# A change to a kernel

A Trainium2 kernel in raw Bass for eight cores. Each change is traced through the code before it is run; then its result is given, and at the end why.

## The inputs

From the reference program:

~~~python
D_MODEL = 1024
BATCH = 1
SEQ = 1024
DEPTH = 2
N_MIXERS = 4
HEAD_DIM = 64
N_HEADS = D_MODEL // HEAD_DIM
D_FF = 4 * D_MODEL
Q_BLOCK = 128
ROPE_THETA = 500000.0
ROT_DIM = HEAD_DIM // 4
RMS_EPS = 1e-6
NEG_INF = -1e30
FORCE_SCORE = 1e9
POOL_WINDOWS = (2, 4, 8, 16)
POOL_GROUP = D_MODEL // len(POOL_WINDOWS)
CONV_WIDTH = 3
NSA_KV_HEADS = 4
NSA_GROUP = N_HEADS // NSA_KV_HEADS
CMP_BLOCK = 32
CMP_STRIDE = 16
SLC_BLOCK = 64
SLC_TOPK = 16
WIN = 512
CMP_HIDDEN = 256
kernel_name = "hybrid_fox_pool_conv_nsa_trunk"
~~~

The reference program's inputs, by name, type and shape, before any split over the cores:

~~~text
x: float32 [1, 1024, 1024]
positions: int32 [1024]
l0_norm_mix: float32 [1024]
l0_fox_w_qkv: float32 [1024, 3072]
l0_fox_w_f: float32 [1024, 16]
l0_fox_b_f: float32 [16]
l0_fox_w_o: float32 [1024, 1024]
l0_norm_mlp: float32 [1024]
l0_mlp_w1: float32 [1024, 4096]
l0_mlp_w2: float32 [4096, 1024]
l1_norm_mix: float32 [1024]
l1_pool_w: float32 [4, 256, 256]
l1_pool_scale: float32 [1024]
l1_norm_mlp: float32 [1024]
l1_mlp_w1: float32 [1024, 4096]
l1_mlp_w2: float32 [4096, 1024]
l2_norm_mix: float32 [1024]
l2_conv_w_in: float32 [1024, 3072]
l2_conv_w: float32 [3, 1024]
l2_conv_w_out: float32 [1024, 1024]
l2_norm_mlp: float32 [1024]
l2_mlp_w1: float32 [1024, 4096]
l2_mlp_w2: float32 [4096, 1024]
l3_norm_mix: float32 [1024]
l3_nsa_w_in: float32 [1024, 2608]
l3_nsa_cmp_pe_k: float32 [32, 64]
l3_nsa_cmp_w1_k: float32 [2048, 256]
l3_nsa_cmp_w2_k: float32 [256, 64]
l3_nsa_cmp_pe_v: float32 [32, 64]
l3_nsa_cmp_w1_v: float32 [2048, 256]
l3_nsa_cmp_w2_v: float32 [256, 64]
l3_nsa_w_o: float32 [1024, 1024]
l3_norm_mlp: float32 [1024]
l3_mlp_w1: float32 [1024, 4096]
l3_mlp_w2: float32 [4096, 1024]
final_norm: float32 [1024]
~~~

## The kernel

This version passes the check below. Parts that the changes do not touch are left out, as marked.

~~~python
from contextlib import ExitStack
import itertools
import numpy as np
import concourse.bass as bass
from concourse import mybir
F32 = mybir.dt.float32
F32R = mybir.dt.float32r
ACT = mybir.ActivationFunctionType
ALU = mybir.AluOpType
CORES = 8
T = 1024
D = 1024
P = 128
KD = D // P
HEADS = 16
HD = 64
PAIRS = HEADS // 2
FF = 4096
NF = FF // P
WINDOWS = (2, 4, 8, 16)
HALO = max(WINDOWS)
OWN = T // CORES
QN = OWN + HALO
Q2 = 2 * QN
FIRST_Q = T - QN
NT = T // P
HALF = 512
V_WIDTHS = (384, 384, 256)
V_FIRST = (0, 3, 6)
V_BEHIND = 2
VG = V_WIDTHS[0] + HEADS
V0_ORDER = (4, 5, 6, 7, 0, 1, 2, 3)
X_PIECES = [(0, HALF, HALF + 2 * P), (0, HALF + 2 * P, T), (0, 0, HALF), (1, HALF, T), (1, 0, HALF)]
X_PIECES += [(k, 0, T) for k in range(2, KD)]
FIRST_PIECES = 3
X_LANDED = [sum(b - a for k2, a, b in X_PIECES[:n] if k2 == k) for n, (k, _, _) in enumerate(X_PIECES)]
SCALE = HD ** -0.5
EPS = 1e-6
NEG = -1e30
KB = 1024
ARENA = 206 * KB
RING_A, RING_B = 5, 16
SQ_BUFS = 3
STAT_BEHIND = 0
SPLIT_AHEAD = 14
STAT_AT = 14
O_EARLY = 2
O_AHEAD = 5
O_LAST = 4
GROUP = HALF // P
STACK = (slice(0, HALO), slice(32, 32 + HALO), slice(64, 64 + HALO))
STACKED = STACK[2].stop
GROUPS = NF // GROUP
FIRST_GROUPS = 3
KPAIRS = KD // 2
POOL_AT = 6
POOL_EARLY = 1
POOL_BEFORE_STAT = 2
WINDOWS_AHEAD = 4
IDLE_FIRST, IDLE_POOL = 3, 1
FIRST_LIMIT = 8
FIRST_AHEAD = 2
UP1_AHEAD = 15
TAIL_AHEAD = 8
# ... lines 65 to 85 left out
UNITS = unit_order()
U = {name: n for n, name in enumerate(UNITS)}
FIRST_B = U["o", 0]
PLAIN = ("o", "up0", "dn0")
SPLITS = list(itertools.accumulate(int(name[0] not in PLAIN) for name in UNITS))
UP1_ORDER = [name for name in UNITS if name[0] == "up1"]
def build(nc, weights, w_vg, x_t, x_own, b_f, gains, pool_scale, key_cols, mask, tri_in, ident_in, band_in, band_halo_in,
          gain_out, out):
    ctx = ExitStack()
    with ctx:
        def sem(name):
            return ctx.enter_context(nc.semaphore(name))
        base = (nc.sbuf_base + 31) // 32 * 32
        ctx.enter_context(nc.sbuf_tensor("arena", [P, ARENA // 4], F32))
        def at(name, shape, dt, off):
            return nc.alloc_sbuf_tensor_at(name, shape, dt, offset=base + off)
        ident = at("ident", [P, P], F32, 0)
        ones = at("ones", [P, P], F32, 1024)
# ... lines 104 to 116 left out
        GT = NT * HEADS
# ... lines 118 to 121 left out
        XG = 16 * KB
        xg = at("x_gain_parts", [P, 2 * KD * T], F32R, XG)
        VK = 80 * KB
        v_sb = [at(f"values{g}", [P, NT * n], F32, VK + off) for g, (n, off) in enumerate(zip(V_WIDTHS, (0, 20 * KB, 0)))]
        k_sb = at("keys", [P, T], F32, VK + 16 * KB)
        sq_x = [at(f"x_squares{i}", [P, T], F32, VK + 16 * KB + 4 * KB * i) for i in range(SQ_BUFS)]
        sq_sum = at("x_squares_sum", [P, T], F32, VK + 28 * KB)
        RA = 112 * KB
        LP = 144 * KB
# ... lines 131 to 136 left out
        OT = 180 * KB
        o_sb = at("attn_out", [P, PAIRS * QN], F32, OT)
        HT = 189 * KB
        q_sb = [at(f"queries{i}", [P, QN], F32, HT + 576 * i) for i in range(2)]
        SC = HT + 4608
        sum_tmp = [at(f"sum_tmp{i}", [P, NT * Q2 // 2], F32, off) for i, off in enumerate((SC, OT + 4608))]
        max_all = at("max_all", [P, Q2], F32, SC + 4608)
        rstd_row = at("rstd_row", [P, QN], F32, SC + 5760)
        row_inv = at("row_inv", [P, QN], F32, SC + 7488)
        q_half = at("q_half", [P, QN], F32, SC + 8640)
        diag = at("rstd_diagonals", [P, 2 * P], F32, SC)
# ... lines 148 to 169 left out
        def ring_slot(n, off):
            return (at(f"w_raw{n}", [P, 1024], F32, off), at(f"w_lo{n}", [P, 1024], F32R, off),
                    at(f"w_hi{n}", [P, 1024], F32R, off + 4 * KB))
        A_PLACES = [RA + 8 * KB * i for i in range(4)] + [LP + 27648]
# ... lines 174 to 176 left out
        def place_a(u):
            return (u + 2) % RING_A
# ... lines 179 to 184 left out
        def slot_of(u):
            if u < 2:
                return slot_first[u]
            return ring_a[place_a(u)] if u < FIRST_B else ring_b[(u - FIRST_B) % RING_B]
        ps = ctx.enter_context(nc.psum_tensor("acc", [P, 8 * HALF], F32))
        def bank(b, n=HALF):
            return ps[:, b * HALF:b * HALF + n]
# ... lines 192 to 205 left out
        diag_done, row_full, row_done = sem("diag_done"), sem("row_full"), sem("row_done")
        gate_step, gate_act = sem("gate_step"), sem("gate_act")
        col_full, ncol_done = sem("col_full"), sem("ncol_done")
        proj_full = sem("proj_full")
        v_done = sem("v_done")
        scale_done, k_done = sem("scale_done"), sem("k_done")
        q_half_done, q_step = sem("q_half_done"), sem("q_step")
        s_full, s_used, idle_ready = sem("s_full"), sem("s_used"), sem("idle_ready")
        max_step, max_done, sub_done, exp_done = sem("max_step"), sem("max_done"), sem("sub_done"), sem("exp_done")
        sum_step, sum_full, inv_done = sem("sum_step"), sem("sum_full"), sem("inv_done")
        pv_full, o_done = sem("pv_full"), sem("o_done")
# ... lines 217 to 231 left out
        y_out = [sem(f"y_out{i}") for i in range(2)]
        block = ctx.enter_context(nc.Block())
        proj = [("v", 0, t) for t in V0_ORDER] + [("k", 0, 0), ("q", 0), ("k", 0, 1)]
        for p in range(PAIRS - 1):
            proj += [("k", p + 1, 0), ("q", p + 1), ("k", p + 1, 1)]
            if p == V_BEHIND:
                proj += [("v", 1, t) for t in range(NT)]
        proj += [("v", 2, t) for t in range(NT)]
        PROJ = {name: n for n, name in enumerate(proj)}
        K1_BANK, COL_BANK = 7, 6
        LATER_V_BANKS = (4, 5, 0, 1, 2, 3, 4, 5)
        V_PAIR = {1: V_BEHIND, 2: PAIRS - 1}
        proj_banks = list(V0_ORDER)
        for name in proj[NT:]:
            if name[0] == "k" and name[2]:
                proj_banks.append(K1_BANK)
            elif name[0] == "v":
                proj_banks.append(LATER_V_BANKS[name[2]])
            else:
                proj_banks.append(9 - next(b for b in reversed(proj_banks) if b in (4, 5)))
        def proj_bank(n):
            return proj_banks[n]
        PV_BANKS = [6] * (PAIRS - 1) + [4]
        SUM_BANKS = [proj_bank(PROJ["q", p + 2]) for p in range(PAIRS - 2)] + [6, 5]
        def score_psum(t, half):
            return bank(t // 2 % 2 * 2 + half)[:, t % 2 * QN:(t % 2 + 1) * QN]
        def sum_psum(p):
            return bank(SUM_BANKS[p])[:, Q2:Q2 + QN]
        O_BANKS, DN0_BANKS = tuple(range(KD)), (6, 7)
        O_STAT_BANK, DN0_STAT_BANKS, POOL_STAT_BANK = 7, (4, 5), 5
        def z_psum(g):
            return bank(g)[:, 0:2 * P], bank(g)[0:HALO, 2 * P:4 * P]
        def pooled_psum(j):
            return bank(4 + j % 4, P)
        BAND_HALVES = [slice(i * 2 * OWN, (i + 1) * 2 * OWN) for i in range(2)]
        SS = VG + 16
        def xr_cols(j, first=0):
            return slice(j * QN + first, (j + 1) * QN)
        def tokens3(a, n, j0, j1, c0, c1):
            return a[:, :].rearrange("p (k n) -> p k n", n=n)[:, j0:j1, c0:c1]
        def up_banks(i):
            v = ps[:, 2 * (i % 3) * HALF:(2 * (i % 3) + 2) * HALF].rearrange("p (b n) -> p b n", n=HALF)
            return v[:, :, 0:QN]
# ... lines 275 to 309 left out
        LIMIT = split_limits()
        @block.sync
        def _(sp):
            def load_unit(u):
                if u < FIRST_B:
                    if u >= RING_A + 2:
                        sp.wait_ge(*used(u - RING_A))
                    elif u == 1:
                        sp.wait_ge(sq_done, KD - 1)
                        sp.wait_ge(xg_lo, len(X_PIECES) - 1)
                    elif u:
                        sp.wait_ge(proj_full, NT)
                    s = w_in_first[u] if u < 2 else w_in_a[place_a(u)]
                else:
                    b = u - FIRST_B
                    if b < 2:
                        sp.wait_ge(*used(a_left[b]))
                    elif b == 2:
                        sp.wait_ge(pv_full, V_FIRST[2])
                    elif b == 3:
                        sp.wait_ge(s_full, NT // 2 * PAIRS)
                    elif b < RING_B - 2:
                        sp.wait_ge(proj_full, len(proj))
                    elif b < RING_B:
                        sp.wait_ge(pv_full, PAIRS)
                    else:
                        sp.wait_ge(*used(u - RING_B))
                    s = w_in_b[b % RING_B]
                sp.dma_start(slot_of(u)[0][:, :], weights[u]).then_inc(s, 16)
            for n, (k, c0, c1) in enumerate(X_PIECES):
                c = slice(k * VG, (k + 1) * VG)
                if k and X_PIECES[n - 1][0] < k:
                    sp.dma_start(vg_raw[:, c], w_vg[k]).then_inc(vg_in[k], 16)
                piece = x_t[P * (k * T + X_LANDED[n]):P * (k * T + X_LANDED[n] + c1 - c0)]
                sp.dma_start(x_stage[k][:, c0:c1], piece.rearrange("(p t) -> p t", p=P)).then_inc(x_in[n], 16)
                if n == 0:
                    sp.dma_start(vg_raw[:, c], w_vg[k]).then_inc(vg_in[k], 16)
            load_unit(0)
            sp.dma_start(ident[:, :], ident_in).then_inc(ident_s, 16)
            sp.dma_start(mask_sb[:, :], mask).then_inc(mask_s, 16)
            sp.dma_start(bf_sb[:, :], b_f.to_broadcast([P, HEADS])).then_inc(bf_s, 16)
            sp.dma_start(keys_sb[:, :], key_cols).then_inc(keys_s, 16)
            sp.dma_start(tri[:, :], tri_in).then_inc(tri_s, 16)
            sp.dma_start(pscale_sb[:, :], pool_scale).then_inc(pscale_s, 16)
            sp.dma_start(band[:, :], band_in).then_inc(band_s, 16)
            sp.dma_start(band_halo[:, :], band_halo_in).then_inc(band_halo_s, 16)
            for u in range(1, RING_A):
                load_unit(u)
            for u in range(RING_A, len(UNITS)):
                load_unit(u)
                if u == RING_A + 1:
                    sp.wait_ge(ncol_done, 1)
                    sp.dma_start(xr[:, :], x_own).then_inc(xr_s, 16)
                if u == U["up1", FIRST_GROUPS, 0]:
                    sp.wait_ge(dn0_full, KD)
                    sp.dma_start(gain_row[:, :], gain_out.to_broadcast([P, D])).then_inc(gout_s, 16)
            for i in range(2):
                sp.wait_ge(y_done[i], 1)
                sp.dma_start(out[:, i * HALF:(i + 1) * HALF], y_nat[:, i * HALF:(i + 1) * HALF]).then_inc(y_out[i], 16)
            for i in range(2):
                sp.wait_ge(y_out[i], 16)
        @block.gpsimd
        def _(gp):
            gp.memset(ones[:, :], 1.0).then_inc(consts_ready, 1)
            gp.memset(idle_in[:, :], 1.0).then_inc(idle_ready, 1)
            gp.memset(gate_e[:, 0:HEADS], 0.0).then_inc(e_zeroed, 1)
            for p in range(PAIRS):
                gp.wait_ge(max_step, 3 * p + 3)
                gp.partition_all_reduce(max_all[:, :], max_tmp[p % 2][:, 0:Q2], P, bass.bass_isa.ReduceOp.max).then_inc(max_done, 1)
            n = KD * QN
            gp.wait_ge(x1_step, KD)
# ... lines 381 to 399 left out
        def split_wait(eng, u):
            if u < 2:
                eng.wait_ge(w_in_first[u], 16)
            elif u < FIRST_B:
                eng.wait_ge(w_in_a[place_a(u)], 16 * len(range(2, u + 1)[::-RING_A]))
            else:
                b = u - FIRST_B
                eng.wait_ge(w_in_b[b % RING_B], 16 * (b // RING_B + 1))
        @block.scalar
        def _(act):
            split_at = [0]
            def split_until(n):
                for u in range(split_at[0], min(n, len(UNITS))):
                    split_at[0] = u + 1
                    if UNITS[u][0] in PLAIN:
                        continue
                    raw, _, hi = slot_of(u)
                    split_wait(act, u)
                    act.activation(hi[:, :], raw[:, :], ACT.Copy).then_inc(w_hi, 1)
            def root(i, n, ms, rt):
                act.wait_ge(ms_done, i + 1)
                act.activation(rt[:, 0:n], ms[:, 0:n], ACT.Sqrt).then_inc(rt_done, 1)
            def v_part(q, t):
                n = PROJ["v", q, t]
                act.wait_ge(proj_full, n + 1)
                if q == 0:
                    act.wait_ge(gate_step, 1 if t >= 4 else 2)
                elif q == 2 and t == 0:
                    act.wait_ge(pv_full, V_FIRST[1])
                w = V_WIDTHS[q]
                act.activation(v_sb[q][:, t * w:(t + 1) * w], bank(proj_bank(n), w), ACT.Copy,
                               scale=rstd_col[:, t:t + 1]).then_inc(v_done, 1)
            def k_part(p, c):
                n = PROJ["k", p, c]
                act.wait_ge(proj_full, n + 1)
                act.activation(k_sb[:, c * HALF:(c + 1) * HALF], bank(proj_bank(n)), ACT.Copy).then_inc(k_done, 1)
            def q_halves(p):
                n = PROJ["q", p]
                act.wait_ge(proj_full, n + 1)
                if p:
                    act.wait_ge(q_step, 2 * p - 1)
                act.activation(q_half[:, :], ps[:, proj_bank(n) * HALF + QN:proj_bank(n) * HALF + Q2], ACT.Copy).then_inc(q_half_done, 1)
            act.dma_start(gain_sb[:, :], gains).then_inc(gains_s, 16)
            act.wait_ge(consts_ready, 1)
            act.activation(fin[:, 6:7], ones[:, 0:1], ACT.Sqrt).then_inc(consts_ready, 1)
            act.wait_ge(gains_s, 16)
            def weights_hi(k):
                c = slice(k * VG, (k + 1) * VG)
                act.wait_ge(vg_in[k], 16)
                act.activation(vg_hi[:, c], vg_raw[:, c], ACT.Copy).then_inc(vg_hi_done, 1)
            def squares(k):
                if k >= SQ_BUFS:
                    act.wait_ge(sq_added, max(1, k - SQ_BUFS))
                act.activation(sq_x[k % SQ_BUFS][:, :], x_stage[k][:, :], ACT.Square).then_inc(sq_done, 1)
            for n, (k, c0, c1) in enumerate(X_PIECES):
                if k and X_PIECES[n - 1][0] < k:
                    weights_hi(k)
                act.wait_ge(x_in[n], 16)
                act.activation(xg[:, k * T + c0:k * T + c1], x_stage[k][:, c0:c1], ACT.Copy, scale=gain_sb[:, k:k + 1]).then_inc(xg_hi, 1)
                if n == 0:
                    weights_hi(0)
# ... lines 461 to 466 left out
            for t in V0_ORDER:
                v_part(0, t)
            act.wait_ge(gate_step, 3)
            act.activation(gate_l[:, :], gate_z[:, :], ACT.Abs).then_inc(gate_act, 1)
            act.wait_ge(gate_act, 1)
            act.activation(gate_l[:, :], gate_l[:, :], ACT.Exp, scale=-1.0).then_inc(gate_act, 1)
            act.wait_ge(gate_act, 2)
            act.activation(gate_l[:, :], gate_l[:, :], ACT.Ln, bias=1.0).then_inc(gate_act, 1)
            act.wait_ge(row_full, 1)
            act.activation(rstd_row[:, :], bank(6)[:, 2 * P - QN:2 * P], ACT.Copy).then_inc(row_done, 1)
            k_part(0, 0)
            split_until(3)
            q_halves(0)
            split_until(4)
            k_part(0, 1)
            def logits(p, t):
                act.wait_ge(s_full, NT // 2 * p + t // 2 + 1)
                for half in range(2):
                    act.activation(logit[p % 2][:, t * Q2 + half * QN:t * Q2 + (half + 1) * QN], score_psum(t, half), ACT.Identity,
                                   bias=ncol[:, t * HEADS + 2 * p + half:t * HEADS + 2 * p + half + 1],
                                   scale=key_scale[:, t:t + 1]).then_inc(s_used, 1)
            def probs(p, h):
                act.wait_ge(sub_done, 2 * p + h + 1)
                c = slice(h * NT * Q2 // 2, (h + 1) * NT * Q2 // 2)
                act.activation(logit[p % 2][:, c], logit[p % 2][:, c], ACT.Exp).then_inc(exp_done, 1)
            act.wait_ge(ncol_done, 1)
            for t in range(4):
                logits(0, t)
# ... lines 495 to 501 left out
            q_halves(1)
            act.activation(fin[:, 6:7], ones[:, 0:1], ACT.Exp).then_inc(consts_ready, 1)
            split_until(7)
            k_part(1, 1)
# ... lines 506 to 544 left out
            for j in range(KD):
                split_until(LIMIT["o", j])
                act.wait_ge(x1_step, j + 1)
                act.activation(h_t[:, j * QN:(j + 1) * QN], xr[:, xr_cols(j)], ACT.Copy, scale=gain_sb[:, KD + j:KD + j + 1]).then_inc(h_done, 1)
            act.activation(fin[:, 6:7], ones[:, 0:1], ACT.Sqrt).then_inc(consts_ready, 1)
            for i in range(NF // 2):
                act.wait_ge(up_full, i + 1)
# ... lines 552 to 554 left out
            def z_part(g):
                act.wait_ge(z_full, g + 1)
                act.wait_ge(stacks_zeroed, len(WINDOWS))
                own, halo = z_psum(g)
                act.activation(z_stack[g][STACK[0], :], halo, ACT.Copy).then_inc(z_hi_done, 1)
                act.activation(z_hi[:, g * 2 * P:(g + 1) * 2 * P], own, ACT.Copy).then_inc(z_hi_done, 1)
                act.wait_ge(z_hi_done, 2 * g + 1)
                act.activation(z_stack[g][STACK[2], :], z_stack[g][STACK[0], :].bitcast(F32), ACT.Copy).then_inc(z_twice_done, 1)
            for j in range(KD):
                act.wait_ge(x2_step, 2 * j + 2)
# ... lines 565 to 577 left out
            for c in BAND_HALVES:
                act.activation(band_hi[:, c], band[:, c], ACT.Copy, scale=pool_rstd[:, 0:1]).then_inc(band_hi_done, 1)
                if c.start == 0:
                    act.wait_ge(stacks_zeroed, len(WINDOWS) + 1)
# ... lines 582 to 595 left out
            def positive(c):
                act.wait_ge(up1_used, UP1_ORDER.index(("up1", c, KPAIRS - 1)) + 1)
                if c >= 3:
                    act.wait_ge(turned, c - 2)
                act.activation(hid_nat[c % 3][:, :], bank(c % 4), ACT.Relu).then_inc(relu1, 1)
                act.wait_ge(relu1, c + 1)
                act.activation(hid_nat[c % 3][:, :], hid_nat[c % 3][:, :], ACT.Square).then_inc(sq1, 1)
            def hid1_part(c):
                act.wait_ge(turned, c + 1)
                if c >= 3:
                    act.wait_ge(dn1_used, GROUP * (c - 2))
                act.activation(tokens3(hid1[c % 3], 2 * OWN, 0, GROUP, 0, OWN), bank(4 + c % 2).rearrange("p (i n) -> p i n", n=OWN),
                               ACT.Copy).then_inc(hid1_hi, 1)
# ... lines 609 to 629 left out
        def _(dve):
            split_at = [0]
            def split_until(n):
                for u in range(split_at[0], min(n, len(UNITS))):
                    split_at[0] = u + 1
                    if UNITS[u][0] in PLAIN:
                        continue
                    raw, lo, hi = slot_of(u)
                    dve.wait_ge(w_hi, SPLITS[u])
                    dve.tensor_tensor(lo[:, :], raw[:, :], hi[:, :].bitcast(F32), ALU.subtract).then_inc(w_lo, 1)
# ... lines 640 to 652 left out
            def q_scaled(p):
                dve.wait_ge(q_half_done, p + 1)
                dve.tensor_tensor(q_sb[p % 2][:, :], bank(proj_bank(PROJ["q", p]), QN), q_half[:, :], ALU.add).then_inc(q_step, 1)
                dve.wait_ge(q_step, 2 * p + 1)
                if p == 0:
                    dve.wait_ge(row_done, 1)
                dve.tensor_tensor(q_sb[p % 2][:, :], q_sb[p % 2][:, :], rstd_row[:, :], ALU.mult).then_inc(q_step, 1)
            def squares_sum(k):
                if k >= 2:
                    dve.wait_ge(sq_added, k - 1)
                dve.wait_ge(sq_done, k + 1)
                dve.tensor_tensor(sq_sum[:, :], (sq_x[0] if k == 1 else sq_sum)[:, :], sq_x[k % SQ_BUFS][:, :], ALU.add).then_inc(sq_added, 1)
            def weights_lo(k):
                c = slice(k * VG, (k + 1) * VG)
                dve.wait_ge(vg_hi_done, k + 1)
                dve.tensor_tensor(vg_lo[:, c], vg_raw[:, c], vg_hi[:, c].bitcast(F32), ALU.subtract).then_inc(vg_lo_done, 1)
# ... lines 669 to 685 left out
            def gate_rows(t0, t1):
                dve.tensor_tensor(g3(gate_z)[:, t0:t1], ps[:, :].rearrange("p (t n) -> p t n", n=HALF)[:, t0:t1, V_WIDTHS[0]:VG],
                                  rstd_col[:, t0:t1].unsqueeze(2).broadcast_to([P, t1 - t0, HEADS]), ALU.mult).then_inc(gate_step, 1)
# ... lines 689 to 719 left out
            def inverse_sums(p):
                dve.wait_ge(sum_full, p + 1)
                if p:
                    dve.wait_ge(o_done, p)
                dve.reciprocal(row_inv[:, :], sum_psum(p)).then_inc(inv_done, 1)
            def attn_out(p):
                dve.wait_ge(inv_done, p + 1)
                dve.wait_ge(pv_full, p + 1)
                dve.tensor_tensor(o_sb[:, p * QN:(p + 1) * QN], bank(PV_BANKS[p], QN), row_inv[:, :], ALU.mult).then_inc(o_done, 1)
# ... lines 729 to 743 left out
            def shifted(p, h):
                dve.wait_ge(max_done, p + 1)
                v = logit[p % 2][:, :].rearrange("p (t n) -> p t n", n=Q2)[:, h * NT // 2:(h + 1) * NT // 2, :]
                dve.tensor_tensor(v, v, max_all[:, :].unsqueeze(1).broadcast_to([P, NT // 2, Q2]),
                                  ALU.subtract).then_inc(sub_done, 1)
            def sums(p):
                n = NT * Q2
                dve.wait_ge(exp_done, 2 * p + 2)
                if p > 1:
                    dve.wait_ge(sum_full, p - 1)
                for step in range(3):
                    n //= 2
                    if step:
                        dve.wait_ge(sum_step, 3 * p + step)
                    a = logit[p % 2] if step == 0 else sum_tmp[p % 2]
                    dve.tensor_tensor(sum_tmp[p % 2][:, 0:n], a[:, 0:n], a[:, n:2 * n], ALU.add).then_inc(sum_step, 1)
# ... lines 760 to 811 left out
            def z_part(g):
                own, halo = z_psum(g)
                c = slice(g * 2 * P, (g + 1) * 2 * P)
                dve.wait_ge(z_hi_done, 2 * g + 2)
                dve.tensor_tensor(z_lo[:, c], own, z_hi[:, c].bitcast(F32), ALU.subtract).then_inc(z_lo_done, 1)
                dve.tensor_tensor(z_stack[g][STACK[1], :], halo, z_stack[g][STACK[0], :].bitcast(F32), ALU.subtract).then_inc(z_lo_done, 1)
# ... lines 818 to 834 left out
            for i, c in enumerate(BAND_HALVES):
                dve.wait_ge(band_hi_done, 1 if i == 0 else 4)
                dve.scalar_tensor_tensor(band_lo[:, c], band[:, c], pool_rstd[:, 0:1], band_hi[:, c].bitcast(F32), ALU.mult,
                                         ALU.subtract).then_inc(band_lo_done, 1)
# ... lines 839 to 842 left out
            def m_part(j):
                dve.wait_ge(m_hi, j + 1)
                dve.scalar_tensor_tensor(m_t[:, j * 2 * OWN + OWN:(j + 1) * 2 * OWN], xr[:, xr_cols(j, HALO)],
                                         gain_sb[:, 3 * KD + j:3 * KD + j + 1], m_t[:, j * 2 * OWN:j * 2 * OWN + OWN].bitcast(F32),
                                         ALU.mult, ALU.subtract).then_inc(m_lo, 1)
# ... lines 848 to 858 left out
            def hid1_part(c):
                dve.wait_ge(hid1_hi, c + 1)
                h = hid1[c % 3]
                dve.tensor_tensor(tokens3(h, 2 * OWN, 0, GROUP, OWN, 2 * OWN), bank(4 + c % 2).rearrange("p (i n) -> p i n", n=OWN),
                                  tokens3(h, 2 * OWN, 0, GROUP, 0, OWN).bitcast(F32), ALU.subtract).then_inc(hid1_lo, 1)
# ... lines 864 to 897 left out
            dve.tensor_scalar(fin[:, 6:7], nw, r0, None, ALU.mult).then_inc(fin_step, 1)
            dve.wait_ge(fin_step, 6)
            dve.scalar_tensor_tensor(y_nat[:, HALF:D], y_nat[:, HALF:D], fin[:, 6:7], gain_row[:, HALF:D], ALU.mult,
                                     ALU.mult).then_inc(y_done[1], 1)
        @block.tensor
        def _(pe):
            xg_hi_t = lambda k, c0, n: xg[:, k * T + c0:k * T + c0 + n]
            xg_lo_t = lambda k, c0, n: xg[:, (KD + k) * T + c0:(KD + k) * T + c0 + n]
            def bank_free(n):
                if proj_bank(n) < 4:
                    pe.wait_ge(s_used, 2 * NT * (V_PAIR[proj[n][1]] + 1) - 4 * (proj_bank(n) < 2))
                    return
                if proj[n][0] == "q" and proj[n][1] > 2:
                    pe.wait_ge(inv_done, proj[n][1] - 2)
                elif proj[n][0] == "v" and proj_bank(n) in SUM_BANKS[:PAIRS - 2]:
                    pe.wait_ge(inv_done, min(V_PAIR[proj[n][1]], PAIRS - 2))
                name = proj[max(m for m in range(n) if proj_bank(m) == proj_bank(n))]
                pe.wait_ge(*{"v": lambda: (v_done, NT * name[1] + (V0_ORDER.index(name[2]) if name[1] == 0 else name[2]) + 1),
                             "k": lambda: (k_done, 2 * name[1] + name[2] + 1),
                             "q": lambda: (q_step, 2 * name[1] + 1)}[name[0]]())
            def value_step(q, t, k):
                n = PROJ["v", q, t]
                dst = bank(proj_bank(n), V_WIDTHS[q])
                if k == 0:
                    bank_free(n)
                if q == 1:
                    dst = dst.rearrange("p (s n) -> p s n", s=3)
                    slots = parts_a[:, 0:3 * 2048].rearrange("p (s n) -> p s n", s=3)
                    lo, hi = slots[:, :, k * P:(k + 1) * P], slots[:, :, 1024 + k * P:1024 + (k + 1) * P]
                    if t == 0 and k == 0:
                        pe.wait_ge(w_lo, U["v", 1, 2] + 1)
                else:
                    u = U["v", 2, k // 4]
                    c = slice(k % 4 * V_WIDTHS[2], (k % 4 + 1) * V_WIDTHS[2])
                    lo, hi = (w[:, c] for w in slot_of(u)[1:])
                    if t == 0 and k % 4 == 0:
                        pe.wait_ge(w_lo, u + 1)
                pe.matmul(dst, xg_hi_t(k, t * P, P), hi, start=(k == 0), stop=False)
                pe.matmul(dst, xg_lo_t(k, t * P, P), hi, start=False, stop=False)
                mm = pe.matmul(dst, xg_hi_t(k, t * P, P), lo, start=False, stop=(k == KD - 1))
                if k == KD - 1:
                    mm.then_inc(proj_full, 1)
            def values(q, t):
                for k in range(KD):
                    value_step(q, t, k)
            def key_step(p, c, k):
                n = PROJ["k", p, c]
                u = U["k", p]
                _, lo, hi = slot_of(u)
                if k == 0:
                    bank_free(n)
                    if c == 0:
                        pe.wait_ge(w_lo, SPLITS[u])
                w = slice(k * P, (k + 1) * P)
                pe.matmul(bank(proj_bank(n)), hi[:, w], xg_hi_t(k, c * HALF, HALF), start=(k == 0), stop=False)
                pe.matmul(bank(proj_bank(n)), hi[:, w], xg_lo_t(k, c * HALF, HALF), start=False, stop=False)
                mm = pe.matmul(bank(proj_bank(n)), lo[:, w], xg_hi_t(k, c * HALF, HALF), start=False, stop=(k == KD - 1))
                if k == KD - 1:
                    mm.then_inc(proj_full, 1)
            def keys(p, c):
                for k in range(KD):
                    key_step(p, c, k)
            def queries(p):
                n = PROJ["q", p]
                bank_free(n)
                u = U["q", p]
                _, lo, hi = slot_of(u)
                pe.wait_ge(w_lo, SPLITS[u])
                both = xg[:, :].rearrange("p (h k t) -> p h k t", h=2, k=KD)
                for k in range(KD):
                    w = slice(k * P, (k + 1) * P)
                    wide = lambda: pe.matmul(bank(proj_bank(n), Q2).rearrange("p (h n) -> p h n", h=2), hi[:, w],
                                             both[:, :, k, FIRST_Q:T], start=(k == 0), stop=(k == KD - 1))
                    if k == 0:
                        wide()
                    pe.matmul(bank(proj_bank(n), QN), lo[:, w], xg_hi_t(k, FIRST_Q, QN), start=False, stop=False)
                    if k:
                        mm = wide()
                mm.then_inc(proj_full, 1)
            def sums(p):
                pe.wait_ge(sum_step, 3 * p + 3)
                if p < PAIRS - 2:
                    pe.wait_ge(q_step, 2 * (p + 2) + 1)
                if p == PAIRS - 2:
                    pe.wait_ge(o_done, p)
                if p == PAIRS - 1:
                    pe.wait_ge(v_done, NT * len(V_WIDTHS))
                for half in range(2):
                    mm = pe.matmul(sum_psum(p)[half * HD:(half + 1) * HD, :], ones[:, 0:HD], sum_tmp[p % 2][:, half * QN:(half + 1) * QN],
                                   start=True, stop=True)
                mm.then_inc(sum_full, 1)
            def scores(p):
                pe.wait_ge(q_step, 2 * p + 2)
                for c in range(2):
                    pe.wait_ge(k_done, 2 * p + c + 1)
                    for b in (2 * c, 2 * c + 1):
                        done = NT // 2 * p + b
                        if done >= 2:
                            pe.wait_ge(s_used, 4 * (done - 1))
                        if p == V_BEHIND + 1 and b < 2:
                            pe.wait_ge(v_done, NT + LATER_V_BANKS.index(2 * b + 1) + 1)
                        for t in (2 * b, 2 * b + 1):
                            for half in range(2):
                                r = slice(half * HD, (half + 1) * HD)
                                mm = pe.matmul(score_psum(t, half), k_sb[r, t * P:(t + 1) * P], q_sb[p % 2][r, :], start=True, stop=True)
                        mm.then_inc(s_full, 1)
                    if p < PAIRS - 1:
                        for k in range(4 * c, 4 * c + 4):
                            key_step(p + 1, 0, k)
                    else:
                        for k in range(KD):
                            value_step(2, c, k)
            def weighted_values(p):
                if PV_BANKS[p] in PV_BANKS[:p]:
                    pe.wait_ge(o_done, p)
                if PV_BANKS[p] == SUM_BANKS[p]:
                    pe.wait_ge(inv_done, p + 1)
                out_v = bank(PV_BANKS[p], QN)
                g = max(i for i, first in enumerate(V_FIRST) if first <= p)
                for t in range(NT):
                    pe.wait_ge(v_done, NT * g + t + 1 if g else NT)
                    if t % 4 == 0:
                        pe.wait_ge(exp_done, 2 * p + t // 4 + 1)
                    for half in range(2):
                        c, q = t * V_WIDTHS[g] + (p - V_FIRST[g]) * P + half * HD, t * Q2 + half * QN
                        mm = pe.matmul(out_v[half * HD:(half + 1) * HD, :], v_sb[g][:, c:c + HD], logit[p % 2][:, q:q + QN],
                                       start=(t == 0), stop=(t == NT - 1))
                mm.then_inc(pv_full, 1)
            def idle(b, n, src):
                for _ in range(n):
                    pe.matmul(bank(b), ones[:, :], src[:, :], start=True, stop=True)
# ... lines 1029 to 1032 left out
                def first_row(tiles):
                    pe.wait_ge(vg_hi_done, 1)
                    pe.wait_ge(xg_hi, n + 1)
                    for t in tiles:
                        pe.matmul(bank(t, VG), xg_hi_t(0, t * P, P), vg_hi[:, 0:VG], start=True, stop=False)
                    pe.wait_ge(xg_lo, n + 1)
                    for t in tiles:
                        pe.matmul(bank(t, VG), xg_lo_t(0, t * P, P), vg_hi[:, 0:VG], start=False, stop=False)
                    pe.wait_ge(vg_lo_done, 1)
                    for t in tiles:
                        pe.matmul(bank(t, VG), xg_hi_t(0, t * P, P), vg_lo[:, 0:VG], start=False, stop=False)
# ... lines 1044 to 1053 left out
                        mm.then_inc(proj_full, 1)
                        if t == V0_ORDER[STAT_BEHIND]:
                            pe.wait_ge(sq_added, KD - 1)
                            for tile in range(NT):
                                mm = pe.matmul(bank(V0_ORDER[0])[:, SS + tile:SS + tile + 1], sq_sum[:, tile * P:(tile + 1) * P], ones[:, 0:1],
                                               start=True, stop=True)
                            mm.then_inc(stat_full, 1)
            keys(0, 0)
            pe.wait_ge(diag_done, 1)
            pe.wait_ge(v_done, V0_ORDER.index(6) + 1)
            pe.matmul(bank(6, 2 * P), ones[:, :], diag[:, :], start=True, stop=True).then_inc(row_full, 1)
            queries(0)
            keys(0, 1)
            pe.wait_ge(v_done, NT)
            pe.wait_ge(tri_s, 16)
            pe.wait_ge(row_done, 1)
            pe.wait_ge(gate_step, 6 + NT - 1)
            pe.matmul(bank(COL_BANK, GT), tri[:, :], gate_a[:, :], start=True, stop=False)
            pe.matmul(bank(COL_BANK, GT), ones[:, :], gate_e[:, :], start=False, stop=True).then_inc(col_full, 1)
            for p in range(PAIRS):
                scores(p)
                if p < PAIRS - 1:
                    queries(p + 1)
                    keys(p + 1, 1)
                    if p:
                        sums(p - 1)
                        weighted_values(p - 1)
                    if p == V_BEHIND:
                        for t in range(NT):
                            values(1, t)
                else:
                    sums(p - 1)
                    for t in range(2, NT):
                        values(2, t)
                    weighted_values(p - 1)
                    sums(p)
                    weighted_values(p)
            pe.wait_ge(s_used, 2 * NT * PAIRS)
            def attn_product(j, k):
                u = U["o", j]
                if k == 0:
                    split_wait(pe, u)
                if j == 0 or k == PAIRS - 1:
                    pe.wait_ge(o_done, k + 1)
                mm = pe.matmul(bank(O_BANKS[j], QN), slot_of(u)[0][:, k * P:(k + 1) * P], o_sb[:, k * QN:(k + 1) * QN],
                               start=(k == 0), stop=(k == PAIRS - 1))
                if k == PAIRS - 1:
                    mm.then_inc(o_full, 1)
# ... lines 1102 to 1109 left out
            def up(f, k):
# ... lines 1111 to 1116 left out
                if f == 0:
                    pe.wait_ge(h_done, max(k + 1, 2))
                mm = pe.matmul(bank(2 * (i % 3) + half, QN), slot_of(u)[0][:, k * P:(k + 1) * P], h_t[:, k * QN:(k + 1) * QN],
                               start=(k == 0), stop=(k == KD - 1))
# ... lines 1121 to 1125 left out
            for f in range(2, NF):
                for k in range(KD):
                    up(f, k)
                if f == STAT_AT:
                    pe.wait_ge(sq1_step, 4)
                    pe.matmul(bank(O_STAT_BANK, QN), ones[:, :], sq_r[:, 0:QN], start=True, stop=True).then_inc(o_stat, 1)
            def pool_product(g):
                u = U["pool", g // 2]
# ... lines 1134 to 1146 left out
            def pool_windows(j):
# ... lines 1148 to 1154 left out
                pe.wait_ge(band_hi_done, 3)
                pe.wait_ge(band_lo_done, 2 if g < 2 else 3)
                if j >= 4:
                    pe.wait_ge(x3_done, j - 3)
                pe.matmul(out_p, z_hi[:, z], band_hi[:, own], start=True, stop=False)
                pe.matmul(halo_p, z_stack[g][:, zh], band_stack[:, halo], start=False, stop=False)
                pe.matmul(out_p, z_hi[:, z], band_lo[:, own], start=False, stop=False)
                pe.matmul(out_p, z_lo[:, z], band_hi[:, own], start=False, stop=True).then_inc(pooled, 1)
            pe.wait_ge(inv1_step, 1)
            for j in range(KD):
                if j >= 2:
                    pe.wait_ge(x2_step, 2 * (j - 2) + 1)
                for part in range(NF // KD):
                    u = U["dn0", j, part]
                    split_wait(pe, u)
                    for kk in range(KD):
# ... lines 1171 to 1173 left out
                        mm = pe.matmul(bank(DN0_BANKS[j % 2], QN), slot_of(u)[0][:, kk * P:(kk + 1) * P], hid[:, k * QN:(k + 1) * QN],
                                       start=(k == 0), stop=(k == NF - 1))
                    mm.then_inc(*((dn0_used, 1) if part < NF // KD - 1 else (dn0_full, 1)))
                if j == POOL_AT:
                    for g in range(POOL_EARLY):
                        pool_product(g)
            def stat(first, last, start):
                for i, c in enumerate((HALO, 0)):
                    mm = pe.matmul(bank(DN0_STAT_BANKS[i], 1), sq_r[:, first + c:first + c + P], ones[:, 0:1], start=start, stop=last)
                mm.then_inc(dn0_stat, 1)
# ... lines 1184 to 1205 left out
            def turn(c):
                pe.wait_ge(sq1, c + 1)
                if c >= 2:
                    pe.wait_ge(hid1_lo, c - 1)
                else:
                    pe.wait_ge(nat_done, c + 1)
                if c == 1:
                    pe.wait_ge(inv3_step, 1)
                for i in range(GROUP):
                    mm = pe.transpose(bank(4 + c % 2)[:, i * P:(i + 1) * P], hid_nat[c % 3][:, i * P:(i + 1) * P], ident[:, :])
                mm.then_inc(turned, 1)
# ... lines 1217 to 1289 left out
    def tiles(w, c0, n):
        return w.reshape(-1, P, w.shape[1])[:, :, c0:c0 + n].transpose(1, 0, 2).reshape(P, -1)
# ... lines 1292 to 1304 left out
def kernel(**inputs):
# ... lines 1306 to 1320 left out
    for core in range(CORES):
# ... lines 1322 to 1333 left out
    args = [nc.dram_tensor(f"in_{n}", cores[0][n].shape, F32, kind="ExternalInput").ap() for n in names]
    args.append(nc.dram_tensor("out", (OWN, D), F32, kind="ExternalOutput").ap())
# ... lines 1336 to 1339 left out
~~~

## The check

Each version is built for the chip and then run in the instruction-level simulator with its race detector on. The run must end, and the outputs must be finite and agree with the reference within bounds. A version can fail by a data race, a semaphore race, a deadlock, NaN or inf, wrong values, a read of memory that it has not written, or a refusal by the build. The simulator fills memory that was never written with NaN and refuses most reads of bytes that still belong to an earlier tile. The race detector takes semaphore waits and drains, with what follows from them, as order. Queue order serves between TensorE's matmuls and transposes, except in the row-tile case below; on another engine it does not order a compute instruction's write after an earlier compute instruction's read, whatever the distance. It also counts as data races, when nothing orders them, two engines on one PSUM bank and 32-partition quadrant, reads included; two matmuls from different row tiles of one tiling mode into one bank and quadrant; and two Pool instructions in which different Q7 cores both read or both write the same 16 partitions, the cores being counted from each operand's start partition. A wait on an engine's compute instruction covers its earlier compute instructions. Most reads of SBUF or PSUM bytes last written under another tensor's name are refused, padding included.

## Change 1, to the kernel above

~~~diff
--- before.py
+++ after.py
@@ -24,6 +24,8 @@
 Q2 = 2 * QN
 FIRST_Q = T - QN
 NT = T // P
+TILES = 3
+TILE_GROUPS = -(-NT // TILES)
 HALF = 512
 V_WIDTHS = (384, 384, 256)
 V_FIRST = (0, 3, 6)
@@ -238,23 +240,27 @@
                 proj += [("v", 1, t) for t in range(NT)]
         proj += [("v", 2, t) for t in range(NT)]
         PROJ = {name: n for n, name in enumerate(proj)}
-        K1_BANK, COL_BANK = 7, 6
-        LATER_V_BANKS = (4, 5, 0, 1, 2, 3, 4, 5)
-        V_PAIR = {1: V_BEHIND, 2: PAIRS - 1}
+        ROW_BANK, COL_BANK = 5, 6
+        K0_BANK, Q_BANK, K1_BANK = 7, 6, 0
+        FIRST_BANKS = {("k", 0, 0): 4, ("q", 0): 6, ("k", 0, 1): 7}
+        LATER_V_BANKS = {1: (1, 2, 3, 4, 5, 1, 6, 7), 2: (7, 6, 0, 1, 2, 3, 4, 5)}
         proj_banks = list(V0_ORDER)
         for name in proj[NT:]:
-            if name[0] == "k" and name[2]:
-                proj_banks.append(K1_BANK)
+            if name in FIRST_BANKS:
+                proj_banks.append(FIRST_BANKS[name])
             elif name[0] == "v":
-                proj_banks.append(LATER_V_BANKS[name[2]])
+                proj_banks.append(LATER_V_BANKS[name[1]][name[2]])
             else:
-                proj_banks.append(9 - next(b for b in reversed(proj_banks) if b in (4, 5)))
+                proj_banks.append(Q_BANK if name[0] == "q" else K1_BANK if name[2] else K0_BANK)
         def proj_bank(n):
             return proj_banks[n]
-        PV_BANKS = [6] * (PAIRS - 1) + [4]
-        SUM_BANKS = [proj_bank(PROJ["q", p + 2]) for p in range(PAIRS - 2)] + [6, 5]
+        PV_BANKS = [Q_BANK] * (PAIRS - 1) + [4]
+        SUM_BANKS = [K0_BANK] * (PAIRS - 1) + [5]
         def score_psum(t, half):
-            return bank(t // 2 % 2 * 2 + half)[:, t % 2 * QN:(t % 2 + 1) * QN]
+            return bank(TILES * half + t // TILES)[:, t % TILES * QN:(t % TILES + 1) * QN]
+        def bank_evicted(p, b):
+            half, i = divmod(b, TILES)
+            return 2 * NT * p + 2 * min(TILES * i + TILES - 1, NT - 1) + half + 1
         def sum_psum(p):
             return bank(SUM_BANKS[p])[:, Q2:Q2 + QN]
         O_BANKS, DN0_BANKS = tuple(range(KD)), (6, 7)
@@ -327,7 +333,7 @@
                     elif b == 2:
                         sp.wait_ge(pv_full, V_FIRST[2])
                     elif b == 3:
-                        sp.wait_ge(s_full, NT // 2 * PAIRS)
+                        sp.wait_ge(s_full, TILE_GROUPS * PAIRS)
                     elif b < RING_B - 2:
                         sp.wait_ge(proj_full, len(proj))
                     elif b < RING_B:
@@ -473,14 +479,14 @@
             act.wait_ge(gate_act, 2)
             act.activation(gate_l[:, :], gate_l[:, :], ACT.Ln, bias=1.0).then_inc(gate_act, 1)
             act.wait_ge(row_full, 1)
-            act.activation(rstd_row[:, :], bank(6)[:, 2 * P - QN:2 * P], ACT.Copy).then_inc(row_done, 1)
+            act.activation(rstd_row[:, :], bank(ROW_BANK)[:, 2 * P - QN:2 * P], ACT.Copy).then_inc(row_done, 1)
             k_part(0, 0)
             split_until(3)
             q_halves(0)
             split_until(4)
             k_part(0, 1)
             def logits(p, t):
-                act.wait_ge(s_full, NT // 2 * p + t // 2 + 1)
+                act.wait_ge(s_full, TILE_GROUPS * p + t // TILES + 1)
                 for half in range(2):
                     act.activation(logit[p % 2][:, t * Q2 + half * QN:t * Q2 + (half + 1) * QN], score_psum(t, half), ACT.Identity,
                                    bias=ncol[:, t * HEADS + 2 * p + half:t * HEADS + 2 * p + half + 1],
@@ -904,17 +910,36 @@
             xg_hi_t = lambda k, c0, n: xg[:, k * T + c0:k * T + c0 + n]
             xg_lo_t = lambda k, c0, n: xg[:, (KD + k) * T + c0:(KD + k) * T + c0 + n]
             def bank_free(n):
-                if proj_bank(n) < 4:
-                    pe.wait_ge(s_used, 2 * NT * (V_PAIR[proj[n][1]] + 1) - 4 * (proj_bank(n) < 2))
-                    return
-                if proj[n][0] == "q" and proj[n][1] > 2:
-                    pe.wait_ge(inv_done, proj[n][1] - 2)
-                elif proj[n][0] == "v" and proj_bank(n) in SUM_BANKS[:PAIRS - 2]:
-                    pe.wait_ge(inv_done, min(V_PAIR[proj[n][1]], PAIRS - 2))
-                name = proj[max(m for m in range(n) if proj_bank(m) == proj_bank(n))]
-                pe.wait_ge(*{"v": lambda: (v_done, NT * name[1] + (V0_ORDER.index(name[2]) if name[1] == 0 else name[2]) + 1),
-                             "k": lambda: (k_done, 2 * name[1] + name[2] + 1),
-                             "q": lambda: (q_step, 2 * name[1] + 1)}[name[0]]())
+                name, b = proj[n], proj_bank(n)
+                kind, p = name[0], name[1]
+                if kind != "v" and p == 0:
+                    pe.wait_ge(v_done, V0_ORDER.index(b) + 1)
+                elif kind == "k" and name[2]:
+                    pe.wait_ge(s_used, bank_evicted(p - 1, K1_BANK))
+                elif kind == "k":
+                    if p < 3:
+                        pe.wait_ge(k_done, 2 * p)
+                    else:
+                        pe.wait_ge(inv_done, p - 2)
+                    if p == V_BEHIND + 2:
+                        pe.wait_ge(v_done, 2 * NT)
+                elif kind == "q":
+                    if p == 1:
+                        pe.wait_ge(ncol_done, 1)
+                    elif p == 2:
+                        pe.wait_ge(q_step, 2 * p - 1)
+                    else:
+                        pe.wait_ge(o_done, p - 2)
+                    if p == V_BEHIND + 2:
+                        pe.wait_ge(v_done, 2 * NT - 1)
+                elif b == Q_BANK:
+                    pe.wait_ge(o_done, V_BEHIND if p == 1 else PAIRS - 2)
+                elif b == K0_BANK:
+                    pe.wait_ge(inv_done, V_BEHIND if p == 1 else PAIRS - 2)
+                elif p == 1 and b in LATER_V_BANKS[1][:name[2]]:
+                    pe.wait_ge(v_done, NT + LATER_V_BANKS[1].index(b) + 1)
+                else:
+                    pe.wait_ge(s_used, bank_evicted(V_BEHIND if p == 1 else PAIRS - 1, b))
             def value_step(q, t, k):
                 n = PROJ["v", q, t]
                 dst = bank(proj_bank(n), V_WIDTHS[q])
@@ -977,41 +1002,29 @@
             def sums(p):
                 pe.wait_ge(sum_step, 3 * p + 3)
                 if p < PAIRS - 2:
-                    pe.wait_ge(q_step, 2 * (p + 2) + 1)
-                if p == PAIRS - 2:
-                    pe.wait_ge(o_done, p)
-                if p == PAIRS - 1:
-                    pe.wait_ge(v_done, NT * len(V_WIDTHS))
+                    pe.wait_ge(k_done, 2 * (p + 2) + 1)
+                else:
+                    pe.wait_ge(v_done, 2 * NT + (1 if p == PAIRS - 2 else NT))
                 for half in range(2):
                     mm = pe.matmul(sum_psum(p)[half * HD:(half + 1) * HD, :], ones[:, 0:HD], sum_tmp[p % 2][:, half * QN:(half + 1) * QN],
                                    start=True, stop=True)
                 mm.then_inc(sum_full, 1)
             def scores(p):
                 pe.wait_ge(q_step, 2 * p + 2)
-                for c in range(2):
-                    pe.wait_ge(k_done, 2 * p + c + 1)
-                    for b in (2 * c, 2 * c + 1):
-                        done = NT // 2 * p + b
-                        if done >= 2:
-                            pe.wait_ge(s_used, 4 * (done - 1))
-                        if p == V_BEHIND + 1 and b < 2:
-                            pe.wait_ge(v_done, NT + LATER_V_BANKS.index(2 * b + 1) + 1)
-                        for t in (2 * b, 2 * b + 1):
-                            for half in range(2):
-                                r = slice(half * HD, (half + 1) * HD)
-                                mm = pe.matmul(score_psum(t, half), k_sb[r, t * P:(t + 1) * P], q_sb[p % 2][r, :], start=True, stop=True)
+                pe.wait_ge(k_done, 2 * p + 2)
+                if p:
+                    pe.wait_ge(s_used, 2 * NT * p)
+                if p == V_BEHIND + 1:
+                    pe.wait_ge(v_done, NT + 6)
+                for t in range(NT):
+                    for half in range(2):
+                        r = slice(half * HD, (half + 1) * HD)
+                        mm = pe.matmul(score_psum(t, half), k_sb[r, t * P:(t + 1) * P], q_sb[p % 2][r, :], start=True, stop=True)
+                    if t % TILES == TILES - 1 or t == NT - 1:
                         mm.then_inc(s_full, 1)
-                    if p < PAIRS - 1:
-                        for k in range(4 * c, 4 * c + 4):
-                            key_step(p + 1, 0, k)
-                    else:
-                        for k in range(KD):
-                            value_step(2, c, k)
             def weighted_values(p):
-                if PV_BANKS[p] in PV_BANKS[:p]:
-                    pe.wait_ge(o_done, p)
-                if PV_BANKS[p] == SUM_BANKS[p]:
-                    pe.wait_ge(inv_done, p + 1)
+                if p < PAIRS - 2:
+                    pe.wait_ge(q_step, 2 * (p + 2) + 1)
                 out_v = bank(PV_BANKS[p], QN)
                 g = max(i for i, first in enumerate(V_FIRST) if first <= p)
                 for t in range(NT):
@@ -1060,19 +1073,21 @@
                             mm.then_inc(stat_full, 1)
             keys(0, 0)
             pe.wait_ge(diag_done, 1)
-            pe.wait_ge(v_done, V0_ORDER.index(6) + 1)
-            pe.matmul(bank(6, 2 * P), ones[:, :], diag[:, :], start=True, stop=True).then_inc(row_full, 1)
+            pe.wait_ge(v_done, V0_ORDER.index(ROW_BANK) + 1)
+            pe.matmul(bank(ROW_BANK, 2 * P), ones[:, :], diag[:, :], start=True, stop=True).then_inc(row_full, 1)
             queries(0)
             keys(0, 1)
             pe.wait_ge(v_done, NT)
             pe.wait_ge(tri_s, 16)
             pe.wait_ge(row_done, 1)
             pe.wait_ge(gate_step, 6 + NT - 1)
+            pe.wait_ge(q_step, 1)
             pe.matmul(bank(COL_BANK, GT), tri[:, :], gate_a[:, :], start=True, stop=False)
             pe.matmul(bank(COL_BANK, GT), ones[:, :], gate_e[:, :], start=False, stop=True).then_inc(col_full, 1)
             for p in range(PAIRS):
                 scores(p)
                 if p < PAIRS - 1:
+                    keys(p + 1, 0)
                     queries(p + 1)
                     keys(p + 1, 1)
                     if p:
@@ -1082,6 +1097,8 @@
                         for t in range(NT):
                             values(1, t)
                 else:
+                    for t in range(2):
+                        values(2, t)
                     sums(p - 1)
                     for t in range(2, NT):
                         values(2, t)
~~~

### Trace

1. Hunks in order.
 - Constants: `TILES = 3`, `TILE_GROUPS = 3`.
 - Bank tables: row in bank 5, column in 6, later `k(p,0)` in 7, `q` in 6, `k(p,1)` in 0, sums 0 to 6 in 7, PV 0 to 6 in 6. Values group 1 takes (1,2,3,4,5,1,6,7) and group 2 takes (7,6,0,1,2,3,4,5). Scores take banks 0 to 5. `bank_evicted` is new.
 - SP: the `s_full` count of the unit with b == 3.
 - ACT: `rstd_row` reads bank 5; `logits` waits by groups of three.
 - PE `bank_free`: rewritten waits on `v_done`, `s_used`, `k_done`, `inv_done`, `ncol_done`, `q_step` and `o_done`.
 - PE `sums`, `scores`, `weighted_values`: new waits; projections are no longer interleaved with scores.
 - Start: row matmul in bank 5, and a `q_step` wait before the column product.
 - Pair loop: `keys(p+1,0)` stands after `scores`; the last pair runs `values(2,0)` and `values(2,1)` before `sums(6)`.

2. Shapes. QN is 144, so three score tiles take 432 of 512 columns. t=0..2 use banks 0 and 3, t=3..5 use 1 and 4, t=6,7 use 2 and 5. The halves read partitions 0-63 and 64-127, which are different row tiles. Do they meet in one bank and quadrant? `TILES * half + t // TILES` keeps half 0 in banks 0-2 and half 1 in 3-5. Closed.

3. Counts. `s_full` rises at t=2, 5 and 7: three per pair, 24 over eight pairs. `TILE_GROUPS * p + t // TILES + 1` gives 1 for t=0, 2 for t=5 and 3 for t=7; for pair 7, t=7 it gives 24. SP waits for 24. These printed uses agree.

4. `bank_evicted(p,b)`. ACT increments in order t0h0, t0h1, and so on. Bank 0 gives 16p+5, which is t2h0. Bank 1 at p=2 gives 32+10+1=43, which is t5h0. Bank 5 at p=7 gives 112+14+2=128, the last. Each is the bank's final read.

5. Start. `k(0,0)` waits `v_done` 1 for bank 4, `q(0)` waits 3 for bank 6, and `k(0,1)` waits 4 for bank 7. The row matmul waits 2 for bank 5, matching `V0_ORDER`. The gate reads of banks 4-7 precede these, since `v_part` waits `gate_step`. ACT reads bank 5 before `row_done`, which PE waits for before `scores(0)`. Bank 6 passes from `q(0)` to the column product behind `q_step` 1, whose addition itself waits for the ACT half. Could this wait cycle with the DVE's column work? DVE lines 689 to 719 are left out, so its queue position cannot be checked. The printed ACT order has `q_halves(0)` before `ncol_done`, so no printed cycle exists.

6. Scores and key storage. `scores(0)` waits `k_done` 2, freeing banks 4 and 7; `v_done` 8 has passed. `scores(1)` waits `k_done` 4 and `s_used` 16, so bank 0 with `k(1,1)` and all score banks are clear. Does `k_part(p+1,0)` overwrite `k_sb` under a score read? It waits `proj_full` for keys that PE issues after every score of pair p, and matmuls complete in order by the Trainium skill's TensorE page. Closed.

7. Bank 7. `k(1,0)` waits `k_done` 2 after `k(0,1)`. `k(2,0)` waits `k_done` 4. `sums(0)` waits `k_done` 5, clearing `k(2,0)`. `k(3,0)` waits `inv_done` 1, clearing `sums(0)`. For the middle trip, `sums(1)` waits `k_done` 7, then `v(1,7)` waits `inv_done` 2, then `k(4,0)` waits `v_done` 16. At the end, `v(2,0)` waits `inv_done` 6 after `sums(5)`, and `sums(6)` waits `v_done` 17, exactly the eviction of `v(2,0)`. Closed.

8. Bank 6. `q(1)` waits `ncol_done`. `q(2)` waits `q_step` 3, the read of `q(1)`. `weighted_values(0)` waits `q_step` 5, the read of `q(2)`. `q(3)` waits `o_done` 1. `v(1,6)` waits `o_done` 2 after PV 1, and `q(4)` waits `v_done` 15. `q(7)` waits `o_done` 5, and PV 5 waits `q_step` 15.

9. Bank 6, last trip. `values(2,1)` waits `o_done` 6, clears PV 5 and writes bank 6. ACT reads it in `v_part(2,1)`, the 18th `v_done`. The next writer is `weighted_values(6)`. Its new leading wait is guarded by `if p < PAIRS - 2`, false for p=6. At t=0, `pe.wait_ge(v_done, NT * g + t + 1 if g else NT)` gives 16+0+1=17, and `exp_done` 13 follows. The two t=0 matmuls then write bank 6. Count 18 is awaited only at t=1, after those writes.

10. Is the read ordered by another wait? `sums(6)` waits `v_done` 17 and, through `sum_step` 21, `exp_done` 14. `values(2,2)` to `values(2,7)` write banks 0 to 5 and wait `s_used` up to 128; none waits for `v_done` 18. Elapsed matmul time is not order. Cover would need `v_part(2,1)` ahead of `probs(6,1)` or `logits(7,7)` in the ACT queue. That part, lines 506 to 544, is left out. The Exp preload before `k_part(1,1)` hints that `probs(p)` comes soon after `k_part(p+1,1)`, ahead of the group 2 values, so cover from `exp_done` looks unlikely. Cover from `s_used` 128 stays open. On the printed lines, a TensorE write and a ScalarE read of one bank have no order.

11. Group 1 values. t=0 in bank 1 waits `s_used` 43; t=5 in bank 1 waits `v_done` 9, the eviction of `v(1,0)`. Bank 0 is avoided because it holds `k(3,1)`. `scores(3)` waits `v_done` 14, which covers t=0..5 in banks 1-5. Closed.

12. Final pair. `sums(7)` in bank 5 waits `v_done` 24, clearing banks 4 and 5; PV 7 uses bank 4 after it on the PE queue. `sums(6)` in bank 7 is read before `inv_done` 7, and `o_done` 7 follows from it, which the output product with j=0, k=6 awaits.

13. Progress. `q(p)` now needs `o_done` p-2 where `inv_done` p-2 was enough. Could `attn_out` sit behind `q_scaled(p)` on DVE? The printed helper only needs `pv_full`, already issued one pair earlier; the loop placing it is left out. No deadlock follows from printed lines.

14. Weighing. Spans, counts and nearly every bank transfer close on a named wait. The exception is bank 6 from `v(2,1)` to `weighted_values(6)`: it needs 18 and has 17 at its first write. Unless hidden ACT order supplies the edge, the race detector reports a PSUM race there, before any numeric comparison. Hidden DVE order leaves a smaller deadlock risk. The forecast is a data race, with real uncertainty from the omitted ACT loop.

Verdict before the run: it fails with a data race (chance of passing: 40 in 100).

### Result

The version failed with a data race.

~~~text
PsumBankConflict: PSUM bank conflict (core 0): PE WRITE(acc) and the earlier Activation READ(acc) both use PSUM bank 6, partitions 0-31, and nothing orders them: the earlier instruction is Activation instruction #240 and engine PE is only synchronized with Activation instructions through #239.
Prior Instruction I-1047 : ACT Activation wait:S[proj_full]>=42 out=[dt.float32@values2_74_set+256:[[2048, 128], [1, 256]]] in=[dt.float32@acc_set+3072:[[4096, 128], [1, 256]], 0, dt.float32@rstd_col_56_set+1:[[8, 128], [1, 1]], 0] func=ActivationFunctionType.Copy  update:S[v_done]++1
Current Instruction I-3695 :  PE Matmult wait:S[exp_done]>=13 out=[dt.float32@acc_set+3072:[[4096, 64], [1, 144]]] in=[dt.float32@logit0_91_set:[[2304, 128], [1, 144]], dt.float32@values2_74_set:[[2048, 128], [1, 64]]] start_tensor_calc=True stop_tensor_calc=False tile_size=(128, 64) tile_position=(0, 0) 
~~~

## Trying a fix

Step 9 found this fault. The `proj_full` count 42 in the Activation read is `("v", 2, 1)`, read from bank 6; the PE write with `exp_done` 13 is `weighted_values(6)` at t=0. Its first write needs `v_done` 18 but has only 17.

~~~diff
--- before.py
+++ after.py
@@ -1026,4 +1026,6 @@
                 if p < PAIRS - 2:
                     pe.wait_ge(q_step, 2 * (p + 2) + 1)
+                elif p == PAIRS - 2:
+                    pe.wait_ge(v_done, 2 * NT + LATER_V_BANKS[2].index(Q_BANK) + 1)
                 out_v = bank(PV_BANKS[p], QN)
                 g = max(i for i, first in enumerate(V_FIRST) if first <= p)
~~~

`LATER_V_BANKS[2].index(Q_BANK) + 1` is 2, so PE waits for `v_done` 18 before pair 6 writes bank 6. The same call already waits for 18 at t=1, and its only increment follows t=7, so no new cycle arises. `sums(7)` waits for 24 before banks 5 and 4 are reused, and the output products have `o_done`. What remains is a fault after this point in left-out lines, a small risk. Chance of passing: 90 in 100.

The patched version passed the check.

The patched version passed, confirming that a wait for `v_done` 18 ahead of the first bank 6 write closes the reported race and leaves no other fault that the check finds; it was not run on a chip. The patch cures the fault. It holds back only the t=0 matmuls of pair 6, which need that order, and every bank reassignment of the change stays.

## Why change 1 failed

The deciding rule is the check's, echoed by the Trainium skill's PSUM page: two engines on one bank and quadrant need a semaphore between them. In the earlier kernel group 2 never used bank 6; its tile 1 went to bank 5, so `weighted_values(6)` met no value tile there, and its wait for `o_done` covered the pair before it. On a chip an overlap raises a collision and can corrupt the read; whether the two overlap there was not tried.

The trace in hindsight. The forecast was right, by the right cause. Step 9 decided it, with the exact bank, the 17 awaited and the 18 needed. Step 13 is false where it says "The printed helper only needs `pv_full`": `attn_out` first has `dve.wait_ge(inv_done, p + 1)`, so it needs both. The bank counts 43 and 128 in step 4 hold, as do 21 and 14 in step 10. Step 10 left cover through `s_used` 128 open, resting on left-out ACT lines, and guessed from the Exp preload that `exp_done` gives none; the message settles both, since PE is synchronized only through #239. Step 13's deadlock doubt rested on a left-out DVE loop. The patched version keeps that order and ran to the end in the simulator.

To carry over. When PSUM banks are reassigned, list each bank's users to the last trip and require the next writer's first matmul to be ordered after the previous reader, by a wait for its count or by another wait that implies it; without such cover, a wait inside the loop that reaches the count one tile later is too late.
